# A change to a kernel

A Trainium2 kernel in Tile for eight cores. Each change is traced through the code before it is run; then its result is given, and at the end why.

## The inputs

From the reference program:

~~~python
D_MODEL = 1024
BATCH = 1
SEQ = 1024
DEPTH = 1
D_FF = 2816
CONV_K = 4
CHUNK = 64
EPS = 1e-6
GDN_HEADS = 8
GDN_HEAD_DIM = 128
GDN_W = GDN_HEADS * GDN_HEAD_DIM
SSM_HEADS = 16
SSM_HEAD_DIM = 64
SSM_GROUPS = 2
SSM_STATE = 128
SSM_W = SSM_HEADS * SSM_HEAD_DIM
SSM_BC_W = 2 * SSM_GROUPS * SSM_STATE
MIX_W = GDN_W + SSM_W
IN_W = 4 * GDN_W + 2 * GDN_HEADS + 2 * SSM_W + SSM_BC_W + SSM_HEADS
DT_MIN = 0.001
DT_MAX = 0.1
A_MIN = 1.0
A_MAX = 16.0
kernel_name = "hybrid_gdn_mamba2_macaron"
_drawn_inputs = setup_float32
def setup_float32(seed: int = 0) -> dict:
    key = jax.random.key(0)
    ks = jax.random.split(key, 23)
    f32 = jnp.float32
    def dense(k, shape, fan_in):
        return jax.random.normal(k, shape, f32) * (fan_in ** -0.5)
    def gain(k, shape):
        return 1.0 + 0.02 * jax.random.normal(k, shape, f32)
    def dt_bias(k, n):
        dt = jnp.exp(jax.random.uniform(k, (DEPTH, n), f32, math.log(DT_MIN), math.log(DT_MAX)))
        return dt + jnp.log(-jnp.expm1(-dt))
    def a_log(k, n):
        return jnp.log(jax.random.uniform(k, (DEPTH, n), f32, A_MIN, A_MAX))
    return {
        "x": jax.random.normal(ks[0], (BATCH, SEQ, D_MODEL), f32),
        "ffn1_norm": gain(ks[1], (DEPTH, D_MODEL)),
        "ffn1_w_gate": dense(ks[2], (DEPTH, D_MODEL, D_FF), D_MODEL),
        "ffn1_w_up": dense(ks[3], (DEPTH, D_MODEL, D_FF), D_MODEL),
        "ffn1_w_down": dense(ks[4], (DEPTH, D_FF, D_MODEL), D_FF),
        "mix_norm": gain(ks[5], (DEPTH, D_MODEL)),
        "w_in": dense(ks[6], (DEPTH, D_MODEL, IN_W), D_MODEL),
        "gdn_conv_w": dense(ks[7], (DEPTH, CONV_K, 3 * GDN_W), CONV_K),
        "gdn_a_log": a_log(ks[8], GDN_HEADS),
        "gdn_dt_bias": dt_bias(ks[9], GDN_HEADS),
        "gdn_norm_w": gain(ks[10], (DEPTH, GDN_HEAD_DIM)),
        "ssm_conv_w": dense(ks[11], (DEPTH, CONV_K, SSM_W + SSM_BC_W), CONV_K),
        "ssm_conv_b": 0.02 * jax.random.normal(ks[12], (DEPTH, SSM_W + SSM_BC_W), f32),
        "ssm_a_log": a_log(ks[13], SSM_HEADS),
        "ssm_dt_bias": dt_bias(ks[14], SSM_HEADS),
        "ssm_d": 1.0 + 0.1 * jax.random.normal(ks[15], (DEPTH, SSM_HEADS), f32),
        "ssm_norm_w": gain(ks[16], (DEPTH, SSM_W)),
        "w_out": dense(ks[17], (DEPTH, MIX_W, D_MODEL), MIX_W),
        "ffn2_norm": gain(ks[18], (DEPTH, D_MODEL)),
        "ffn2_w_gate": dense(ks[19], (DEPTH, D_MODEL, D_FF), D_MODEL),
        "ffn2_w_up": dense(ks[20], (DEPTH, D_MODEL, D_FF), D_MODEL),
        "ffn2_w_down": dense(ks[21], (DEPTH, D_FF, D_MODEL), D_FF),
        "final_norm": gain(ks[22], (D_MODEL,)),
    }
def setup_float32(seed=0):
    import zlib
    import numpy as np
    out = dict(_drawn_inputs(seed))
    spreads = {}
    factors = {'ffn1_norm': 5.068,
     'mix_norm': 2.769,
     'gdn_norm_w': 53.665,
     'ssm_conv_b': 19.326,
     'ssm_norm_w': 119.6,
     'ffn2_norm': 28.744,
     'final_norm': 22.579,
     'ssm_d': 39.44}
    for name, (base, spread) in spreads.items():
        noise = np.random.default_rng([zlib.crc32(name.encode()), seed]).standard_normal(out[name].shape)
        drawn = base * np.exp(spread * noise) if base else spread * noise
        out[name] = jnp.asarray(drawn.astype(out[name].dtype))
    for name, factor in factors.items():
        out[name] = (out[name] * factor).astype(out[name].dtype)
    return out
def setup_inputs():
    return {k: jnp.asarray(v).astype(jnp.bfloat16) for k, v in setup_float32(0).items()}
~~~

## The kernel

This version passes the check below. Parts that the changes do not touch are left out, as marked.

~~~python
import numpy as np
import ml_dtypes
from concourse import mybir
import concourse.bass as bass
BF = mybir.dt.bfloat16
F32 = mybir.dt.float32
I32 = mybir.dt.int32
AF = mybir.ActivationFunctionType
ALU = mybir.AluOpType
EPS = 1e-6
RG = [list(range(8))]
ALLC = ("core_a", "core_b", "hbm")
NEG = -1.0e9
def input_shard_spec():
    return {
        "ffn1_w_gate": (None, None, ALLC),
        "ffn1_w_up": (None, None, ALLC),
        "ffn2_w_gate": (None, None, ALLC),
        "ffn2_w_up": (None, None, ALLC),
    }
def _constants():
    i = np.arange(128)
    ident = np.eye(128, dtype=np.float32)
# ... lines 24 to 28 left out
    cols = [ident, ones, epsr, np.tile(maskneg, (1, 4))]
# ... lines 30 to 35 left out
    sel = np.zeros((128, 12), np.float32)
# ... lines 37 to 43 left out
def kernel(tc, ins, outs):
    nc = tc.nc
    V, S, T, G, Y = nc.vector, nc.scalar, nc.tensor, nc.gpsimd, nc.sync
# ... lines 47 to 51 left out
    with tc.sbuf_pool(name="w", bufs=1) as W, tc.sbuf_pool(name="t", bufs=1) as P, \
            tc.psum_pool(name="mm", bufs=4) as PM, tc.psum_pool(name="chain", bufs=2) as PC:
        ca = W.tile([128, 384], BF, name="ca")
        cb = W.tile([128, cb_np.shape[1] - 384], BF, name="cb")
        cf = W.tile([128, 256], F32, name="cf")
        ident, ones, epsr = ca[:, 0:128], ca[:, 128:256], ca[0:2, 256:384]
        mneg4 = cb[:, 0:512]
        lmask = [cb[:, 512 + 128 * l:640 + 128 * l] for l in range(7)]
        lm0T = cb[:, 1408:1536]
        sel0, nsel0 = 1536, 1548
        triu_f, ones_f = cf[:, 0:128], cf[:, 128:256]
        prow1 = W.tile([8, 128], BF, name="prow1")
        prow = W.tile([128, 128], BF, name="prow")
        srow = W.tile([1, 16], BF, name="srow")
        xh = [W.tile([128, 4, 1024], BF, name=f"x{i}", tag=f"x{i}") for i in range(2)]
        x = [xh[i // 4][:, i % 4, :] for i in range(8)]
        xo = W.tile([128, 1024], BF, name="xo", tag="xo")
        wgu1 = W.tile([128, 2, 8, 352], BF, name="wgu1", tag="wgu")
        win = W.tile([128, 8, 8, 128], BF, name="win", tag="win")
        wab = W.tile([128, 8, 4], BF, name="wab")
        wd1 = [W.tile([128, n, 1024], BF, name=f"wd1{n}", tag=f"wd{n}") for n in (18, 6)]
# ... lines 73 to 84 left out
        def load_wd(wd, src):
            v = src[0].rearrange("(r f) d -> r f d", f=352)
            for r0, r1 in ((0, 3), (3, 6), (6, 8)):
                t, o = (wd[0], 3 * r0) if r0 < 6 else (wd[1], 0)
                for m, n in ((0, 128), (1, 128), (2, 96)):
                    Y.dma_start(out=t[0:n, o:o + 3 * (r1 - r0), :].rearrange("p (r m) d -> p r m d", m=3)[:, :, m, :],
                                in_=v[r0:r1, 128 * m:128 * m + n, :].rearrange("r p d -> p r d"))
# ... lines 92 to 103 left out
        pc = W.tile([128, 72], F32, name="pc")
        sb4 = W.tile([128, 8], F32, name="sb4")
        pw1 = PC.tile([128, 8], BF, name="pw1", tag="ch0")
        T.transpose(pw1[:], prow1[:], ident[0:8, 0:8])
        V.tensor_copy(pc[:, 28:36], pw1[:])
        def rsqrt(dst, src, scale, bias, shape):
            u = src
            if (scale, bias) != (1.0, 0.0):
                u_ = P.tile(shape, F32, name="nu", tag=f"nu{shape[-1]}")
                V.tensor_scalar(u_[:], src, scale, bias, op0=ALU.mult, op1=ALU.add)
                u = u_[:]
            y = P.tile(shape, F32, name="ny", tag=f"ny{shape[-1]}")
            q = P.tile(shape, F32, name="nq", tag=f"nq{shape[-1]}")
# ... lines 117 to 121 left out
        epst = W.tile([128, 1], F32, name="epst")
        V.memset(epst[:], EPS)
        def order(i, befores):
            for b_ in befores:
                tc.add_manual_dep(i.ins, b_.ins.name, dep, reason="group activation tables")
            return i
        EXPSET = "natural_log_exp_and_others"
        def expset(befores):
            return order(S.preload_act_table_set(EXPSET), befores)
        def rsqrt_act(dst, src, scale, shape, pre_, bias=None):
            u = P.tile(shape, F32, name="nu", tag=f"nu{shape[-1]}")
            order(S.activation(u[:], src, AF.Ln, bias=epst[0:shape[0], 0:1] if bias is None else bias, scale=scale), [pre_])
            return order(S.activation(dst, u[:], AF.Exp, scale=-0.5), [pre_])
        hT1 = [W.tile([128, 8, 512], BF, name=f"hT1{i}", tag=f"hA{i}") for i in range(2)]
        ssq = W.tile([128, 16], F32, name="ssq")
        junk = W.tile([128, 1024], BF, name="junk", tag="hr1")
        hacts = []
        pre0 = expset([])
        def head(c):
            tp = PM.tile([128, 8, 128], BF, name="tp", tag="mm")
            tr = [T.transpose(tp[:, k, :], x[c][:, k * 128:(k + 1) * 128], ident) for k in range(8)]
            dst = hT1[c // 4][:, :, (c % 4) * 128:(c % 4 + 1) * 128]
            V.tensor_tensor(dst[:, 0:6], tp[:, 0:6], pc[:, 28:34].unsqueeze(2).broadcast_to([128, 6, 128]), op=ALU.mult)
            for k in (6, 7):
                S.activation(dst[:, k], tp[:, k], AF.Copy, scale=pc[:, 28 + k:29 + k])
            return tr[0], tr[-1]
        def heads(*cs_):
            r = [head(c) for c in cs_]
            return r[0][0], r[-1][1]
        def row_scale(h):
# ... lines 152 to 158 left out
            hl = P.tile([128, 2, 4], BF, name="hl")
# ... lines 160 to 162 left out
            for i in range(2):
                d_ = P.tile([128, 4, 128], BF, name="dd", tag="b1", bufs=4)
# ... lines 165 to 167 left out
            R = PC.tile([128, 512], F32, name="R", tag=f"ch{h}")
            mm = [T.matmul(R[:], lhsT=ones, rhs=dd[i][:].rearrange("p a b -> p (a b)"), start=(i == 0), stop=(i == 1)) for i in range(2)]
            Rsb = P.tile([128, 512], F32, name="Rsb", tag="xn", bufs=3)
# ... lines 171 to 174 left out
        def gate_up(h, wgu, rhs, hid, hooks={}, R=None, ps=None):
            after = []
            def group(acc, w, k0, n, u):
                nonlocal after
                for k in range(8):
                    mm = T.matmul(acc[0:n], lhsT=wgu[:, w, k, k0:k0 + n], rhs=rhs(k), start=(k == 0), stop=(k == 7))
                    order(mm, after)
                    after = []
                mms.append(mm)
                if u in hooks:
                    first, last = hooks[u]()
                    order(first, [mm])
                    after = [last]
            for m, n in ((0, 128), (1, 128), (2, 96)):
                pg = (PC if ps else PM).tile([128, 512], F32, name="pg", tag=ps or "mm")
                group(pg, 0, m * 128, n, 2 * m)
                sg = P.tile([128, 512], BF, name="sg", tag="b1", bufs=4)
                gin = pg
                if R is not None:
                    gin = P.tile([128, 512], F32, name="gin", tag="f2", bufs=3)
# ... lines 195 to 198 left out
                pu = (PC if ps else PM).tile([128, 512], F32, name="pu", tag=ps or "mm")
# ... lines 200 to 203 left out
        def r4(ap):
            return ap.rearrange("p (c l) -> p c l", l=128)
        def xchg(dst, src, kind):
            n = len(dst.shape)
            with tc.collective(replica_groups=RG, shared_outs=[dst], sems=1) as cc:
                (r,) = cc.sems
                if kind == "a2a":
                    inc = cc.remote_dma_broadcast_einops(dst, src, remote_sem=r, rearrange="R p S f -> S p R f")
                else:
                    inc = cc.remote_dma_broadcast_einops(dst, src, remote_sem=r, repeat="R p f -> S p R f")
                cc.wait_inc(r, inc, acquire=[dst])
        def gate_up_x(h, wgu, rhs, nm, hooks={}, R=None, ps=None):
            hid = W.tile([128, 8, 3, 64], BF, name=f"hid{h}", tag=f"hid{h}")
            G.memset(hid[96:128, :, 2, :], 0.0)
            hidws.append(gate_up(h, wgu, rhs, hid, hooks, R, ps))
            hr = W.tile([128, 8, 192], BF, name=f"hr{nm}{h}", tag=f"hr{h}")
            xchg(hr[:], hid[:].rearrange("p s m j -> p s (m j)"), "a2a")
            return hr
        def down(h, wd, hr, res, hooks={}, t0=0, nt=64, tail=0):
            w_ = 4 if tail else 8
            pd = [PM.tile([128, w_, nt], F32, name="pd", tag="mm") for _ in range(8 // w_)]
            kts = [(r, m, n) for r in range(8) for m, n in ((0, 128), (1, 128), (2, 96))]
            after = []
            def kt(i, cbks):
                r, m, n = kts[i]
                t, o = wd[r]
                for cbk in cbks:
                    mm = T.matmul(pd[cbk // w_][:, cbk % w_, :], lhsT=t[0:n, o + m, cbk * 128:(cbk + 1) * 128], rhs=hr[0:n, r, m * 64 + t0:m * 64 + t0 + nt],
                                  start=(i == 0 and cbk % w_ == 0), stop=(i == 23), skip_group_check=True)
                    order(mm, after)
                    after[:] = []
                return mm
            for i in range(24 - tail):
                mm = kt(i, range(8))
                if i in hooks:
                    first, last = hooks[i]()
                    order(first, [mm])
                    after = [last]
            for hf in ((range(0, 4), range(4, 8)) if tail else ()):
                for i in range(24 - tail, 24):
                    kt(i, hf)
            xn = P.tile([128, 8, nt], F32, name="xn", tag="xn", bufs=3)
            for sl, p_ in zip(halves(tail), pd):
                V.scalar_tensor_tensor(xn[:, sl], p_[:], 0.5, res[:, sl], op0=ALU.mult, op1=ALU.add)
            return xn
        def halves(tail):
            return (slice(0, 4), slice(4, 8)) if tail else (slice(0, 8),)
        def norm_a(xn, wcol):
            sq = P.tile([128, 8, 64], BF, name="sq", tag="b1", bufs=4)
            S.activation(sq[:], xn[:], AF.Square, scale=1.0 / 32)
            xw = P.tile([128, 8, 64], F32, name="xw", tag="f2", bufs=3)
            V.tensor_tensor(xw[:], xn[:], pc[:, wcol:wcol + 8].unsqueeze(2).broadcast_to([128, 8, 64]), op=ALU.mult)
            return sq, xw
        def norm_b(h, sq, xw, pre_=None):
            pn = PC.tile([128, 64], F32, name="pn", tag=f"ch{h}")
            mm = [T.matmul(pn[:], lhsT=ones[0:2, :], rhs=epsr[:, 0:64], start=True, stop=False)]
            mm += [T.matmul(pn[:], lhsT=ones, rhs=sq[:, k, :], start=False, stop=(k == 7)) for k in range(8)]
            rs = P.tile([128, 64], F32, name="rs")
            if pre_ is None:
                rsqrt(rs[:], pn[:], 1.0, 0.0, [128, 64])
            else:
                acts.append(rsqrt_act(rs[:], pn[:], 1.0, [128, 64], pre_, 0.0))
            hn = P.tile([128, 8, 64], BF, name="hn", tag="b1", bufs=4)
            w = V.tensor_tensor(hn[:], xw[:], rs[:].unsqueeze(1).broadcast_to([128, 8, 64]), op=ALU.mult)
            return hn, w, mm[0], mm[-1]
        def gather(hn, nm, tag):
            hg = W.tile([128, 8, 512], BF, name=nm, tag=tag)
            xchg(hg[:], hn[:].rearrange("p k j -> p (k j)"), "ag")
            return hg
        Rs = [[], []]
        def scale_hook(h):
            R, mm = row_scale(h)
            Rs[h].append(R)
            return mm[0], mm[-1]
        hr = [gate_up_x(0, wgu1, (lambda k: hT1[0][:, k, :]), "a",
                        {0: lambda: scale_hook(0), 1: lambda: heads(4, 5), 2: lambda: heads(6, 7)}, Rs[0])]
        pg_ = G.snap(G.partition_id())
        gg_ = G.snap(pg_ // 4)
# ... lines 282 to 298 left out
        G.dma_start(out=srow[:, 5:7], in_=ins["ssm_a_log"][:, bass.ds(pg_ * 2, 2)])
        hr.append(gate_up_x(1, wgu1, (lambda k: hT1[1][:, k, :]), "a", {0: lambda: scale_hook(1)}, Rs[1]))
        for d_ in wl[3:]:
            tc.add_manual_dep(d_.ins, hidws[1].ins.name, sdep, reason="weights after the exchange")
        xT = W.tile([128, 8, 128], F32, name="xT")
        tp = PM.tile([128, 8, 128], BF, name="tp", tag="mm")
        for k in range(8):
            order(T.transpose(tp[:, k, :], xo[:, k * 128:(k + 1) * 128], ident), mms[-1:])
        S.copy(xT[:], tp[:])
        tps = PC.tile([128, 72], BF, name="tps", tag="ch0")
        order(T.transpose(tps[:, 0:68], prow[0:68, :], ident[0:68, 0:68]), mms[-1:])
        V.tensor_copy(pc[:, 0:28], tps[:, 0:28])
        V.tensor_copy(pc[:, 36:68], tps[:, 36:68])
        bps = PC.tile([128, 12], F32, name="bps", tag="ch1")
        order(T.matmul(bps[:, 0:8], lhsT=ones[0:1, :], rhs=srow[:, 0:8], start=True, stop=True), mms[-1:])
        for t in range(2):
            order(T.matmul(bps[t * 64:(t + 1) * 64, 8:9], lhsT=srow[:, 8 + t:9 + t].broadcast_to([1, 64]), rhs=ones[0:1, 0:1],
                           start=True, stop=True), mms[-1:])
        V.tensor_copy(sb4[:], bps[:, 0:8])
        V.tensor_copy(pc[:, 68:69], bps[:, 8:9])
        dg = W.tile([128, 24, 128], BF, name="dg")
        for j in (4, 5, 6, 7, 8, 9, 10, 11, 0, 1, 2, 3, *range(12, 24)):
            V.tensor_scalar(dg[:, j, :], ident, pc[:, j:j + 1], None, op0=ALU.mult)
        x1, hg = [], []
        pre1 = expset(silus)
        negA = W.tile([128, 3], F32, name="negA")
        order(S.activation(negA[:], sb4[:, 4:7], AF.Exp), [pre1])
        V.tensor_scalar(negA[:], negA[:], -1.0, None, op0=ALU.mult)
        wds = [(wd1[0], 3 * r) if r < 6 else (wd1[1], 3 * r - 18) for r in range(8)]
        x1.append(down(0, wds, hr[0], xT[:, :, 0:64]))
        nh0 = norm_a(x1[0], 36)
        def hook0():
            hn, _, first, last = norm_b(0, *nh0, pre1)
            hg.append(gather(hn, "hg0", "x0"))
            return first, last
        x1.append(down(1, wds, hr[1], xT[:, :, 64:128], {5: hook0}))
        nh1 = norm_a(x1[1], 36)
        def ch(h, shape, dt, name):
            return PC.tile(shape, dt, name=name, tag=f"ch{h}")
        exps = [[], []]
        gate_silu = [silus, None]
        last_silus = list(silus)
        def decays(h, pre_, fill=()):
            ex = exps[h]
            def E(*a, **k):
                i = S.activation(*a, **k)
                ex.append(order(i, [pre_]))
                return i
            pab = ch(h, [128, 4, 4], F32, "pab")
            for r in range(8):
                for k in range(8):
# ... lines 350 to 353 left out
            tt = P.tile([128, 4, 4], F32, name=f"tt{h}")
            V.tensor_tensor(tt[:], pab[:], sb4[:, 0:4].unsqueeze(1).broadcast_to([128, 4, 4]), op=ALU.add)
            na = P.tile([128, 4, 4], F32, name=f"na{h}")
            V.scalar_tensor_tensor(na[:], tt[:], -1.0, tt[:], op0=ALU.mult, op1=ALU.min)
            E(na[:], na[:], AF.Exp)
            E(na[:], na[:], AF.Ln, bias=1.0)
            sp = W.tile([128, 4, 4], F32, name=f"sp{h}")
            V.scalar_tensor_tensor(sp[:], tt[:], 0.0, na[:], op0=ALU.max, op1=ALU.add)
            gg = P.tile([128, 4, 3], F32, name=f"gg{h}")
            V.tensor_tensor(gg[:], sp[:, :, 0:3], negA[:].unsqueeze(1).broadcast_to([128, 4, 3]), op=ALU.mult)
            pcs = ch(h, [128, 2, 4, 3], F32, "pcs")
            order(T.matmul(pcs[:, 0], lhsT=triu_f, rhs=gg[:], start=True, stop=True), [f[1] for f in fill[:1]])
            T.matmul(pcs[:, 1], lhsT=ones_f, rhs=gg[:], start=True, stop=True)
            gc = W.tile([128, 4, 3], F32, name=f"gc{h}")
            V.tensor_copy(gc[:], pcs[:, 0])
            spl = P.tile([128, 4, 3, 3], BF, name=f"spl{h}")
            rem = P.tile([128, 4, 3], F32, name=f"rem{h}")
            V.tensor_copy(spl[:, :, :, 0], gc[:])
            V.tensor_tensor(rem[:], gc[:], spl[:, :, :, 0], op=ALU.subtract)
            V.tensor_copy(spl[:, :, :, 1], rem[:])
            V.tensor_tensor(rem[:], rem[:], spl[:, :, :, 1], op=ALU.subtract)
            V.tensor_copy(spl[:, :, :, 2], rem[:])
            ptr = ch(h, [128, 128], BF, "ptr")
            order(T.transpose(ptr[0:36, :], spl[:].rearrange("p a b c -> p (a b c)"), ident), [f[1] for f in fill[1:]])
            gr = P.tile([128, 128], BF, name=f"gr{h}")
            V.tensor_copy(gr[0:36], ptr[0:36])
            bt = P.tile([128, 4, 1], F32, name=f"bt{h}")
            V.tensor_tensor(bt[:], tt[:, :, 3:4], sp[:, :, 3:4], op=ALU.subtract)
            beta = W.tile([128, 4, 1], F32, name=f"beta{h}")
            E(beta[:], bt[:], AF.Exp)
            de = W.tile([128, 4, 3], F32, name=f"de{h}")
            V.tensor_tensor(de[:], pcs[:, 1], gc[:], op=ALU.subtract)
            E(de[:], de[:], AF.Exp)
            et = W.tile([128, 4, 3], F32, name=f"et{h}")
            E(et[:], pcs[:, 1], AF.Exp)
            eg = W.tile([128, 4, 1], F32, name=f"eg{h}")
            E(eg[:], gc[:, :, 0:1], AF.Exp)
            xe = W.tile([128, 4, 2], F32, name=f"xe{h}")
            V.tensor_tensor(xe[:], sp[:, :, 1:3], de[:, :, 1:3], op=ALU.mult)
            d = dict(sp=sp, beta=beta, de=de, et=et, eg=eg, xe=xe, er=[], D=[])
            def mat(q):
                pr = ch(h, [128, 4, 128], F32, "pr") if q == 0 else PM.tile([128, 4, 128], F32, name="pr", tag="mm")
                T.matmul(pr[:].rearrange("p a b -> p (a b)"), lhsT=ident, rhs=mneg4, start=True, stop=False,
                         skip_group_check=True)
                for c in range(4):
                    s_ = sel0 + c * 3 + q
                    T.matmul(pr[:, c, :], lhsT=cb[0:36, s_:s_ + 1].broadcast_to([36, 128]), rhs=gr[0:36, :],
                             start=False, stop=False, skip_group_check=True)
                T.matmul(pr[:].rearrange("p a b -> p (a b)"), lhsT=gr[0:36, :], rhs=cb[0:36, nsel0 + 512 * q:nsel0 + 512 * q + 512],
                         start=False, stop=True, skip_group_check=True)
                D = W.tile([128, 4, 128], BF, name=f"D{h}{q}")
                E(D[:], pr[:], AF.Exp)
                d["D"].append(D)
            def row(q):
                pe = PM.tile([128, 4, 128], F32, name="pe", tag="mm")
                for c in range(4):
                    s_ = sel0 + c * 3 + q
                    T.matmul(pe[:, c, :], lhsT=cb[0:36, s_:s_ + 1].broadcast_to([36, 128]), rhs=gr[0:36, :],
                             start=True, stop=True)
                e = W.tile([128, 4, 128], BF, name=f"er{h}{q}")
                E(e[:], pe[:], AF.Exp)
                d["er"].append(e)
            mat(0)
            d["rest"] = lambda: (mat(1), mat(2), row(0), row(1), row(2))
            return d
        halo = W.tile([128, 6, 4], BF, name="halo")
        V.memset(halo[:], 0.0)
        crow = [4, 0, 8, 16, 20, 12]
        onv = [(), ()]
        brow = [None, None, None, 25, 26, 24]
        scr = [None, None]
        dec = [None, None]
        def ip_a(h, m, befores=(), mid=None, eng=None, after=()):
            pi = PM.tile([128, 512], F32, name="pi", tag="mm")
            mm = [T.matmul(pi[:], lhsT=win[:, m, k, :], rhs=hg[h][:, :, k * 64:(k + 1) * 64], start=(k == 0), stop=(k == 7)) for k in range(8)]
            if mid is not None:
                order(mid(), [mm[-1]])
            if m >= 6:
                return mm[0], mm[-1], order(S.activation(scr[h][:, m, :], pi[:], AF.Silu), befores)
            pre = P.tile([128, 515], BF, name="pre", bufs=5)
            V.tensor_copy(pre[:, 0:3], halo[:, m, 0:3])
            if eng is None:
                order(S.copy(pre[:, 3:515], pi[:]), after)
            else:
                V.tensor_copy(pre[:, 3:515], pi[:])
            if h == 0:
                V.tensor_copy(halo[:, m, 0:3], pre[:, 512:515])
            return mm[0], mm[-1], pre
        def ip_b(h, m, pre, befores):
            if m in onv[h]:
                w = [pc[:, crow[m] + j:crow[m] + j + 1] for j in range(4)]
                t = [wt[:, (5, 8, 5)[m - 3] + j].rearrange("p a b -> p (a b)") for j in range(4)]
                for j in (0, 1):
                    S.activation(t[j], pre[:, j:j + 512], AF.Copy, scale=w[j])
                for j in (2, 3):
                    V.tensor_scalar(t[j], pre[:, j:j + 512], w[j], None, op0=ALU.mult)
                V.tensor_tensor(t[2], t[2], t[3], op=ALU.add)
                V.tensor_tensor(t[0], t[0], t[1], op=ALU.add)
                V.tensor_tensor(t[0], t[0], t[2], op=ALU.add)
                return order(S.activation(scr[h][:, m, :], t[0], AF.Silu, bias=pc[:, brow[m]:brow[m] + 1]), befores)
            pcv = PM.tile([128, 512], F32, name="pcv", tag="mm")
            for j in range(4):
                T.matmul(pcv[:], lhsT=dg[:, crow[m] + j, :], rhs=pre[:, j:j + 512], start=(j == 0), stop=(j == 3))
            bias = {} if brow[m] is None else dict(bias=pc[:, brow[m]:brow[m] + 1])
            return order(S.activation(scr[h][:, m, :], pcv[:], AF.Silu, **bias), befores)
        def inproj(h, m, befores):
            r = ip_a(h, m, befores)[2]
            return r if m >= 6 else ip_b(h, m, r, befores)
        def r4(ap):
            return ap.rearrange("p (c l) -> p c l", l=128)
        def cs(c):
            return slice(c * 128, (c + 1) * 128)
        chain = [dict(), dict()]
        def kprep(h):
            d, z = dec[h], chain[h]
            kT = scr[h][:, 0, :]
            ksq = P.tile([128, 512], BF, name="ksq", tag="b1", bufs=4)
            V.tensor_tensor(ksq[:], kT, kT, op=ALU.mult)
            pk1 = PM.tile([128, 4], F32, name="pk1", tag="mm")
            for c in range(4):
                mm = T.matmul(pk1[:, c:c + 1], lhsT=ksq[:, cs(c)], rhs=ones[:, 0:1], start=True, stop=True)
            ss = W.tile([128, 4, 1], F32, name=f"ss{h}")
            V.tensor_scalar(ss[:, :, 0], pk1[:], EPS, None, op0=ALU.add)
            bp = P.tile([128, 4, 1], F32, name=f"bp{h}")
            V.reciprocal(bp[:], ss[:])
            bq = P.tile([128, 4, 1], BF, name=f"bq{h}")
            V.tensor_tensor(bq[:], bp[:], d["beta"][:], op=ALU.mult)
            V.tensor_tensor(bp[:], bp[:], d["beta"][:], op=ALU.mult)
            bd = P.tile([128, 4, 128], BF, name="bd", tag="b1", bufs=4)
            V.tensor_tensor(bd[:], ident.unsqueeze(1).broadcast_to([128, 4, 128]), bq[:].broadcast_to([128, 4, 128]), op=ALU.mult)
            mids = []
            yield mm, mids
            pb = PM.tile([128, 512], F32, name="pb", tag="mm")
            order(T.matmul(pb[:], lhsT=ones, rhs=bd[:].rearrange("p a b -> p (a b)"), start=True, stop=True), mids)
            kb = P.tile([128, 512], BF, name="kb", tag="b1", bufs=4)
            V.tensor_tensor(kb[:], kT, pb[:], op=ALU.mult)
            pk = PM.tile([128, 4, 128], F32, name="pk", tag="mm")
            for c in range(4):
                T.matmul(pk[:, c, :], lhsT=kT[:, cs(c)], rhs=kb[:, cs(c)], start=True, stop=True)
            AT = P.tile([128, 4, 128], BF, name=f"AT{h}")
            V.tensor_tensor(AT[:], pk[:], d["D"][0][:], op=ALU.mult)
            fw = W.tile([128, 4, 1], F32, name=f"fw{h}")
            V.scalar_tensor_tensor(fw[:], bp[:], -1.0, d["eg"][:], op0=ALU.mult, op1=ALU.mult)
            fu = W.tile([128, 4, 1], F32, name=f"fu{h}")
# ... lines 498 to 500 left out
        def inverse(h):
            z = chain[h]
            AT = z["AT"]
            id4 = ident.unsqueeze(1).broadcast_to([128, 4, 128])
            Ts = TTs = None
            for lev in range(7):
                px = ch(h, [128, 4, 128], F32, "px")
                for c in range(4):
                    T.matmul(px[:, c, :], lhsT=AT[:, c, :], rhs=(ident if lev == 0 else Ts[:, c, :]), start=True, stop=True)
                X = P.tile([128, 4, 128], BF, name=f"X{h}", bufs=2)
                V.tensor_tensor(X[:], px[:], lmask[lev].unsqueeze(1).broadcast_to([128, 4, 128]), op=ALU.mult)
                TTn = P.tile([128, 4, 128], BF, name=f"TTs{h}", bufs=2)
                Tn = P.tile([128, 4, 128], BF, name=f"Ts{h}", bufs=2) if lev < 6 else None
                if lev == 0:
                    V.tensor_tensor(Tn[:], X[:], id4, op=ALU.add)
                    V.tensor_tensor(TTn[:], AT[:], lm0T.unsqueeze(1).broadcast_to([128, 4, 128]), op=ALU.mult)
                    V.tensor_tensor(TTn[:], TTn[:], id4, op=ALU.add)
                else:
                    if lev < 6:
                        pT = ch(h, [128, 4, 128], F32, "pT")
                        for c in range(4):
                            T.matmul(pT[:, c, :], lhsT=TTs[:, c, :], rhs=X[:, c, :], start=True, stop=True)
                        V.tensor_tensor(Tn[:], pT[:], Ts[:], op=ALU.add)
                    pTT = ch(h, [128, 4, 128], F32, "pTT")
                    T.matmul(pTT[:].rearrange("p a b -> p (a b)"), lhsT=ident, rhs=TTs[:].rearrange("p a b -> p (a b)"),
                             start=True, stop=False, skip_group_check=True)
                    for c in range(4):
                        T.matmul(pTT[:, c, :], lhsT=X[:, c, :], rhs=TTs[:, c, :], start=False, stop=True, skip_group_check=True)
                    S.copy(TTn[:], pTT[:])
                Ts, TTs = Tn, TTn
                z["TT"] = TTs
                yield lev
        def tok(src, name):
            p_ = PM.tile([128, 4, 128], BF, name=name, tag="mm")
            for c in range(4):
                T.transpose(p_[:, c, :], src[:, cs(c)], ident)
            return p_
        def scanprep(h):
            d, z = dec[h], chain[h]
            kT, qT, vT = (scr[h][:, i, :] for i in range(3))
            pkt = tok(kT, "pkt")
            kw = P.tile([128, 4, 128], BF, name="kw") if h == 0 else wt[:, 0]
            V.tensor_tensor(kw[:], pkt[:], z["fw"][:].broadcast_to([128, 4, 128]), op=ALU.mult)
            kd = P.tile([128, 4, 128], BF, name="kd") if h == 0 else wt[:, 1]
            V.tensor_tensor(kd[:], pkt[:], d["de"][:, :, 0:1].broadcast_to([128, 4, 128]), op=ALU.mult)
            pvt = tok(vT, "pvt")
            vb = P.tile([128, 4, 128], BF, name="vb") if h == 0 else wt[:, 2]
            V.tensor_tensor(vb[:], pvt[:], z["fu"][:].broadcast_to([128, 4, 128]), op=ALU.mult)
            qsq = P.tile([128, 512], BF, name="qsq", tag="b1", bufs=4)
            S.activation(qsq[:], qT, AF.Square)
            pq1 = PM.tile([128, 4], F32, name="pq1", tag="mm")
            for c in range(4):
                T.matmul(pq1[:, c:c + 1], lhsT=qsq[:, cs(c)], rhs=ones[:, 0:1], start=True, stop=True)
            qe = P.tile([128, 4], F32, name=f"qe{h}")
            V.tensor_scalar(qe[:], pq1[:], EPS, EPS * 128.0, op0=ALU.add, op1=ALU.mult)
            qd = P.tile([128, 4, 128], BF, name="qd") if h == 0 else wt[:, 3]
            V.tensor_tensor(qd[:], r4(qT), d["er"][0][:], op=ALU.mult)
            pqk = PM.tile([128, 4, 128], F32, name="pqk", tag="mm")
            for c in range(4):
                T.matmul(pqk[:, c, :], lhsT=kT[:, cs(c)], rhs=qT[:, cs(c)], start=True, stop=True)
            PT = P.tile([128, 4, 128], BF, name="PT") if h == 0 else wt[:, 4]
            V.tensor_tensor(PT[:], pqk[:], d["D"][0][:], op=ALU.mult)
            z.update(kw=kw, kd=kd, vb=vb, qe=qe, qd=qd, PT=PT)
        Sg = W.tile([128, 128], F32, name="Sg")
        Ss = W.tile([128, 128], F32, name="Ss")
        Sall = [W.tile([128, 5, 128], BF, name=f"Sall{h}", tag=("xo", "Sall1")[h]) for h in range(2)]
        Ssall = [W.tile([128, 5, 128], BF, name=f"Ssall{h}") for h in range(2)]
        def scan(h, pe_after=None, act_after=None):
            d, z = dec[h], chain[h]
            TTs, kw, kd, vb = z["TT"], z["kw"], z["kd"], z["vb"]
            pW = ch(h, [128, 4, 128], F32, "pW")
            for c in range(4):
                T.matmul(pW[:, c, :], lhsT=TTs[:, c, :], rhs=kw[:, c, :], start=True, stop=True)
            Wk = P.tile([128, 4, 128], BF, name="Wk")
            V.tensor_copy(Wk[:], pW[:])
            pU = ch(h, [128, 4, 128], F32, "pU")
            for c in range(4):
                mm = T.matmul(pU[:, c, :], lhsT=TTs[:, c, :], rhs=vb[:, c, :], start=True, stop=True)
                order(mm, [pe_after] if pe_after is not None else [])
            U = P.tile([128, 4, 128], BF, name="U")
# ... lines 581 to 584 left out
            Pk = P.tile([128, 4, 128], BF, name="Pk")
            V.tensor_copy(Pk[:], pP[:])
            KS = ch(h, [128, 4, 128], F32, "KS")
            for c in range(4):
                T.matmul(KS[:, c, :], lhsT=kd[:, c, :], rhs=U[:, c, :], start=(c == 0), stop=True, skip_group_check=True)
            pWT = PM.tile([128, 4, 128], F32, name="pWT", tag="mm")
            for c in range(4):
                T.matmul(pWT[:, c, :], lhsT=kw[:, c, :], rhs=TTs[:, c, :], start=True, stop=True)
            WT = P.tile([128, 4, 128], BF, name="WT")
            S.copy(WT[:], pWT[:])
            for c in range(4):
                first = h == 0 and c == 0
                last = h == 1 and c == 3
                if last:
                    break
                nxt = Sall[h][:, c + 1, :] if c < 3 else Sall[1][:, 0, :]
                if first:
                    V.tensor_copy(nxt, KS[:, c, :])
                    V.tensor_copy(Sg[:], KS[:, c, :])
                    continue
                T.matmul(KS[:, c, :], lhsT=Pk[:, c, :], rhs=Sall[h][:, c, :], start=False, stop=True, skip_group_check=True)
                V.scalar_tensor_tensor(nxt, Sg[:], d["et"][:, c, 0:1], KS[:, c, :], op0=ALU.mult, op1=ALU.add)
                if not (h == 1 and c == 2):
                    V.scalar_tensor_tensor(Sg[:], Sg[:], d["et"][:, c, 0:1], KS[:, c, :], op0=ALU.mult, op1=ALU.add)
            pv = ch(h, [128, 4, 128], F32, "pv")
            for c in range(4):
                z0 = h == 0 and c == 0
                T.matmul(pv[:, c, :], lhsT=TTs[:, c, :], rhs=vb[:, c, :], start=True, stop=z0)
                if not z0:
                    T.matmul(pv[:, c, :], lhsT=WT[:, c, :], rhs=Sall[h][:, c, :], start=False, stop=True)
            vn = P.tile([128, 4, 128], BF, name="vn")
            V.tensor_copy(vn[:], pv[:])
            po = ch(h, [128, 4, 128], F32, "po")
            for c in range(4):
                z0 = h == 0 and c == 0
                if not z0:
                    T.matmul(po[:, c, :], lhsT=z["qd"][:, c, :], rhs=Sall[h][:, c, :], start=True, stop=False)
                T.matmul(po[:, c, :], lhsT=z["PT"][:, c, :], rhs=vn[:, c, :], start=z0, stop=True)
            oss = P.tile([128, 4, 1], F32, name="oss")
            osq = P.tile([128, 128], BF, name="osq")
# ... lines 625 to 628 left out
            on_ = P.tile([128, 4, 128], BF, name="on_", tag="b1", bufs=4)
            V.tensor_tensor(on_[:], po[:], oss[:].broadcast_to([128, 4, 128]), op=ALU.mult)
            pot = ch(h, [128, 512], BF, "pot")
            for c in range(4):
                T.transpose(pot[:, cs(c)], on_[:, c, :], ident)
            z["pot"] = pot
        def gate_gdn(h):
            V.scalar_tensor_tensor(mixs[h][:, :, 0, :], chain[h]["pot"][:].rearrange("p (s j) -> p s j", j=64), pc[:, 27:28],
                                   scr[h][:, 6, :].rearrange("p (s j) -> p s j", j=64), op0=ALU.mult, op1=ALU.mult)
        def ssd_a(h):
            d = dec[h]
            BT, CT, xTt = (scr[h][:, i, :] for i in range(3, 6))
            pg_ = PM.tile([128, 4, 128], F32, name="pg_", tag="mm")
# ... lines 642 to 644 left out
            for q in range(2):
                m_ = wt[:, 5 + q]
                V.tensor_tensor(m_[:], pg_[:], d["D"][1 + q][:], op=ALU.mult)
                M.append(m_)
                c_ = wt[:, 7 + q]
                V.tensor_tensor(c_[:], r4(CT), d["er"][1 + q][:], op=ALU.mult)
                Ch.append(c_)
            pxt = tok(xTt, "pxt")
            pxt4 = pxt[:].rearrange("p c (q e) -> p c q e", q=2)
            xdt = wt[:, 9].rearrange("p c (q e) -> p c q e", q=2)
            V.tensor_tensor(xdt[:], pxt4, d["sp"][:, :, 1:3].unsqueeze(3).broadcast_to([128, 4, 2, 64]), op=ALU.mult)
            xeb = wt[:, 10].rearrange("p c (q e) -> p c q e", q=2)
            V.tensor_tensor(xeb[:], pxt4, d["xe"][:].unsqueeze(3).broadcast_to([128, 4, 2, 64]), op=ALU.mult)
            pbt = tok(BT, "pbt")
            Bt = wt[:, 11]
            S.copy(Bt[:], pbt[:])
            pl = PM.tile([128, 4, 2, 64], F32, name="pl", tag="mm")
            for c in range(4):
                T.matmul(pl[:, c], lhsT=Bt[:, c, :], rhs=xeb[:, c], start=True, stop=True)
            for c in range(4):
                if h == 1 and c == 3:
                    break
                if h == 0 and c == 0:
                    V.tensor_copy(Ss[:], pl[:, c].rearrange("p q e -> p (q e)"))
                else:
                    for q in range(2):
                        V.scalar_tensor_tensor(Ss[:, q * 64:(q + 1) * 64], Ss[:, q * 64:(q + 1) * 64], d["et"][:, c, 1 + q:2 + q],
                                               pl[:, c, q, :], op0=ALU.mult, op1=ALU.add)
                S.copy(Ssall[h][:, c + 1, :] if c < 3 else Ssall[1][:, 0, :], Ss[:])
            py = PM.tile([128, 4, 128], F32, name="py", tag="mm")
            for c in range(4):
                z0 = h == 0 and c == 0
                for q in range(2):
                    T.matmul(py[q * 64:(q + 1) * 64, c, :], lhsT=xdt[:, c, q, :], rhs=M[q][:, c, :],
                             start=True, stop=z0, skip_group_check=True)
                    if not z0:
                        T.matmul(py[q * 64:(q + 1) * 64, c, :], lhsT=Ssall[h][:, c, q * 64:(q + 1) * 64], rhs=Ch[q][:, c, :],
                                 start=False, stop=True, skip_group_check=True)
            chain[h]["py"] = py
        def ssd_b(h):
            xTt, py = scr[h][:, 5, :], chain[h]["py"]
            yt = P.tile([128, 512], F32, name="yt", tag="f2", bufs=3)
            V.scalar_tensor_tensor(yt[:], xTt, pc[:, 68:69], py[:].rearrange("p a b -> p (a b)"), op0=ALU.mult, op1=ALU.add)
            V.tensor_tensor(mixs[h][:, :, 1, :], yt[:].rearrange("p (s j) -> p s j", j=64),
                            scr[h][:, 7, :].rearrange("p (s j) -> p s j", j=64), op=ALU.mult)
        def mix_x(h):
            mr = W.tile([128, 8, 128], BF, name=f"mr{h}", tag=f"hr{h}")
            xchg(mr[:], mixs[h][:].rearrange("p s t j -> p s (t j)"), "a2a")
            return mr
        for h in range(2):
            scr[h] = W.tile([128, 8, 512], BF, name=f"scr{h}", tag=f"hA{h}")
        mixs = [W.tile([128, 8, 2, 64], BF, name=f"mixs{h}", tag=f"hid{h}") for h in range(2)]
        wout = W.tile([128, 16, 1024], BF, name="wout", tag="wd18")
        wt = W.tile([128, 12, 4, 128], BF, name="wt", tag="wd6")
        wgu2 = W.tile([128, 2, 8, 352], BF, name="wgu2", tag="wgu")
        def mid0():
            hn, w, first, last = norm_b(1, *nh1, pre1)
            hg.append(gather(hn, "hg1", "x1"))
            wo = ins["w_out"][0].rearrange("(k p) d -> p k d", p=128)
            ld = [Y.dma_start(out=wout[:, 4 * i:4 * i + 4], in_=wo[:, 4 * i:4 * i + 4]) for i in range(4)]
            for i, nm in enumerate(("ffn2_w_gate", "ffn2_w_up")):
                ld.append(Y.dma_start(out=wgu2[:, i], in_=ins[nm][0].rearrange("(k p) f -> p k f", p=128)))
            for d_ in ld:
                tc.add_manual_dep(d_.ins, w.ins.name, sdep, reason="weights after the exchange")
            return first
        k0 = ip_a(0, 0, (), mid0)
        k0 = ip_b(0, 0, k0[2], acts)
        vq = [ip_a(0, m, eng=V) for m in (2, 1)]
        pre2 = expset([k0])
        dec[0] = decays(0, pre2, vq)
        kp = kprep(0)
        kmm, mids = next(kp)
        bc = [ip_a(0, 3)]
        order(bc[0][0], [kmm])
        mids.append(bc[0][1])
        list(kp)
        k1 = ip_a(1, 0)
        dec[1] = decays(1, pre2)
        g0 = inverse(0)
        next(g0)
        dec[0]["rest"]()
        next(g0)
        bc.append(ip_a(0, 4))
        dec[1]["rest"]()
        late = exps[0] + exps[1]
        next(g0)
        ip_b(1, 0, k1[2], late)
        list(kprep(1))
        g1 = inverse(1)
        for _ in g0:
            next(g1)
        for m, f in zip((2, 1), vq):
            ip_b(0, m, f[2], late)
        scanprep(0)
        for m, f in zip((3, 4), bc):
            ip_b(0, m, f[2], late)
        scan(0)
        for _ in g1:
            pass
        inproj(0, 5, late)
        ssd_a(0)
        for m in (7, 6):
            inproj(0, m, late)
        ssd_b(0)
        gate_gdn(0)
        mixr = [mix_x(0)]
        for m in (2, 1):
            inproj(1, m, late)
        scanprep(1)
        x2, hg2, nas, sqs = [], [], [], []
        def outproj_a(h):
            mr = mixr[h]
            sq = P.tile([128, 8, 64], BF, name="sq", tag="b1", bufs=4)
            sqs.append(S.activation(sq[:], mr[:, :, 64:128], AF.Square, scale=512 ** -0.5))
            pn = PC.tile([128, 2, 64], F32, name="pn2", tag=f"ch{h}")
            mm = [T.matmul(pn[:].rearrange("p g j -> p (g j)"), lhsT=ones[0:2, :], rhs=epsr, start=True, stop=False, skip_group_check=True)]
            mm += [T.matmul(pn[:, r // 4, :], lhsT=ones, rhs=sq[:, r, :], start=False, stop=(r % 4 == 3), skip_group_check=True) for r in range(8)]
            yw = P.tile([128, 8, 64], F32, name="xw", tag="f2", bufs=3)
            V.tensor_tensor(yw[:], mr[:, :, 64:128], pc[:, 60:68].unsqueeze(2).broadcast_to([128, 8, 64]), op=ALU.mult)
            rs = P.tile([128, 2, 64], F32, name="rs2")
            rsqrt(rs[:].rearrange("p g j -> p (g j)"), pn[:].rearrange("p g j -> p (g j)"), 1.0, 0.0, [128, 128])
            yn = P.tile([128, 2, 4, 64], BF, name="yn", tag="b1", bufs=4)
            V.tensor_tensor(yn[:], yw[:].rearrange("p (g r) j -> p g r j", g=2), rs[:].unsqueeze(2).broadcast_to([128, 2, 4, 64]), op=ALU.mult)
            yield mm[0], mm[-1]
            pd = PM.tile([128, 8, 64], F32, name="po_", tag="mm")
            for kt in range(16):
                rhs = mr[:, kt, 0:64] if kt < 8 else yn[:, (kt - 8) // 4, kt % 4, :]
                mm = [T.matmul(pd[:, cbk, :], lhsT=wout[:, kt, cbk * 128:(cbk + 1) * 128], rhs=rhs,
                               start=(kt == 0 and cbk == 0), stop=(kt == 15), skip_group_check=True) for cbk in range(8)]
                if kt % 8 == 0:
                    first = mm[0]
                if kt == 7:
                    yield first, mm[-1]
            xn = P.tile([128, 8, 64], F32, name="xn", tag="xn", bufs=3)
            V.tensor_tensor(xn[:], pd[:], x1[h][:], op=ALU.add)
            x2.append(xn)
            nas.append(norm_a(xn, 44))
            yield first, mm[-1]
        def outproj_b(h):
            hn, w, first, last = norm_b(h, *nas[h])
            hg2.append(gather(hn, f"hgb{h}", f"hA{h}"))
            return first, last, w
        op0 = outproj_a(0)
        p1 = next(op0)
        b1_ = ip_a(1, 3, after=sqs)
        order(p1[0], [b1_[1]])
        p2 = next(op0)
        order(p2[0], [p1[1]])
        scan(1, p2[1], sqs[0])
        c1_ = ip_a(1, 4)
        list(op0)
        outproj_b(0)
        ip_b(1, 3, b1_[2], late)
        ip_b(1, 4, c1_[2], late)
        inproj(1, 5, late)
        ssd_a(1)
        for m in (7, 6):
            inproj(1, m, late)
        gate_gdn(1)
        ssd_b(1)
        mixr.append(mix_x(1))
        wd2 = [W.tile([128, n, 1024], BF, name=f"wd2{t}", tag=t) for n, t in ((4, "x0"), (4, "x1"), (8, "win"), (6, "wd6"), (18, "wd18"))]
        wds = [(wd2[0], 0), (wd2[1], 0), (wd2[2], 0), (wd2[2], 3), (wd2[3], 0), (wd2[3], 3), (wd2[4], 0), (wd2[4], 3)]
        v2 = ins["ffn2_w_down"][0].rearrange("(r f) d -> r f d", f=352)
        def load_wd2(r0, r1):
            t, o = wds[r0]
            return [Y.dma_start(out=t[0:n, o:o + 3 * (r1 - r0), :].rearrange("p (r m) d -> p r m d", m=3)[:, :, m, :],
                                in_=v2[r0:r1, 128 * m:128 * m + n, :].rearrange("r p d -> p r d")) for m, n in ((0, 128), (1, 128), (2, 96))]
        for r0, r1 in ((0, 1), (1, 2), (2, 4)):
            load_wd2(r0, r1)
        op1 = outproj_a(1)
        def hook_b():
            first, last, w = outproj_b(1)
            for d_ in load_wd2(4, 6) + load_wd2(6, 8):
                tc.add_manual_dep(d_.ins, w.ins.name, sdep, reason="weights after the exchange")
            return first, last
        def hook_all():
            a_, b_, c_ = op1
            order(b_[0], [a_[1]])
            order(c_[0], [b_[1]])
            return a_[0], c_[1]
        hr2 = [gate_up_x(0, wgu2, (lambda k: hg2[0][:, :, k * 64:(k + 1) * 64]), "b", {1: hook_all, 2: hook_b}, ps="ch0")]
        hr2.append(gate_up_x(1, wgu2, (lambda k: hg2[1][:, :, k * 64:(k + 1) * 64]), "b"))
        pre3 = expset(silus)
        def fin_a(xn, nt=64, tail=0):
            sq = P.tile([128, 8, nt], BF, name="sq", tag="b1", bufs=4)
            xw = P.tile([128, 8, nt], BF, name="xwb", tag="b1", bufs=4)
            for sl in halves(tail):
                S.activation(sq[:, sl], xn[:, sl], AF.Square)
                V.tensor_tensor(xw[:, sl], xn[:, sl], pc[:, 52:60][:, sl].unsqueeze(2).broadcast_to([128, len(range(8)[sl]), nt]), op=ALU.mult)
            return sq, xw
        def fin_b(h, sq, xw, t0=0, nt=64):
            pn = PC.tile([2 * nt, 1], F32, name="pnf", tag=f"ch{h}")
            mm = [T.matmul(pn[q * nt:(q + 1) * nt], lhsT=sq[:, k, :], rhs=ones[:, 0:1], start=(k == 0), stop=(k == 7))
                  for q in range(2) for k in range(8)]
            pt = PM.tile([2 * nt, 4, 128], BF, name="pt", tag="mm")
            tr = [T.transpose(pt[(k // 4) * nt:(k // 4 + 1) * nt, k % 4, :], xw[:, k, :], ident) for k in range(8)]
            order(tr[0], [mm[-1]])
            rs = P.tile([2 * nt, 1], F32, name="rsf")
            rsqrt_act(rs[:], pn[:], 1.0 / 1024, [2 * nt, 1], pre3)
            ot = P.tile([2 * nt, 512], BF, name="ot", tag="b1", bufs=4)
            V.tensor_scalar(ot[:], pt[:].rearrange("p a b -> p (a b)"), rs[:], None, op0=ALU.mult)
            fg = W.tile([2 * nt, 2, 8, 256], BF, name=f"fg{h}{t0}", tag=f"hA{h}")
# ... lines 848 to 859 left out
        f0 = fin_a(x3)
        x3 = down(1, wds, hr2[1], x2[1][:], {5: lambda: fin_b(0, *f0)}, tail=8)
        fin_b(1, *fin_a(x3, tail=8))
~~~

## The check

Each version is built for the chip and then run in the instruction-level simulator with its race detector on. The run must end, and the outputs must be finite and agree with the reference within bounds. A version can fail by a data race, a semaphore race, a deadlock, NaN or inf, wrong values, a read of memory that it has not written, or a refusal by the build. The simulator fills memory that was never written with NaN and refuses most reads of bytes that still belong to an earlier tile. Tile gives a tile its slot at its first write; tiles of one tag take their slots in the order in which the code first writes them, while other ready work may be reordered; a deadlock over slots is found when the kernel is built.

## Change 1, to the kernel above

~~~diff
--- before.py
+++ after.py
@@ -391,30 +391,37 @@
             xe = W.tile([128, 4, 2], F32, name=f"xe{h}")
             V.tensor_tensor(xe[:], sp[:, :, 1:3], de[:, :, 1:3], op=ALU.mult)
             d = dict(sp=sp, beta=beta, de=de, et=et, eg=eg, xe=xe, er=[], D=[])
-            def mat(q):
-                pr = ch(h, [128, 4, 128], F32, "pr") if q == 0 else PM.tile([128, 4, 128], F32, name="pr", tag="mm")
-                T.matmul(pr[:].rearrange("p a b -> p (a b)"), lhsT=ident, rhs=mneg4, start=True, stop=False,
-                         skip_group_check=True)
+            ng = W.tile([128, 4, 3], F32, name=f"ng{h}")
+            V.tensor_scalar(ng[:], gc[:], -1.0, None, op0=ALU.mult)
+            def sel(p_, q, start):
                 for c in range(4):
                     s_ = sel0 + c * 3 + q
-                    T.matmul(pr[:, c, :], lhsT=cb[0:36, s_:s_ + 1].broadcast_to([36, 128]), rhs=gr[0:36, :],
-                             start=False, stop=False, skip_group_check=True)
-                T.matmul(pr[:].rearrange("p a b -> p (a b)"), lhsT=gr[0:36, :], rhs=cb[0:36, nsel0 + 512 * q:nsel0 + 512 * q + 512],
-                         start=False, stop=True, skip_group_check=True)
+                    T.matmul(p_[:, c, :], lhsT=cb[0:36, s_:s_ + 1].broadcast_to([36, 128]), rhs=gr[0:36, :], start=(start and c == 0),
+                             stop=True, skip_group_check=True)
+            def neg(p_, **k):
+                T.matmul(p_[:].rearrange("p a b -> p (a b)"), lhsT=ident, rhs=mneg4, skip_group_check=True, **k)
+            def decay(p_, q):
                 D = W.tile([128, 4, 128], BF, name=f"D{h}{q}")
-                E(D[:], pr[:], AF.Exp)
+                for c in range(4):
+                    E(D[:, c, :], p_[:, c, :], AF.Exp, bias=ng[:, c, q:q + 1])
                 d["D"].append(D)
-            def row(q):
-                pe = PM.tile([128, 4, 128], F32, name="pe", tag="mm")
-                for c in range(4):
-                    s_ = sel0 + c * 3 + q
-                    T.matmul(pe[:, c, :], lhsT=cb[0:36, s_:s_ + 1].broadcast_to([36, 128]), rhs=gr[0:36, :],
-                             start=True, stop=True)
+            def row(p_, q):
                 e = W.tile([128, 4, 128], BF, name=f"er{h}{q}")
-                E(e[:], pe[:], AF.Exp)
+                E(e[:], p_[:], AF.Exp)
                 d["er"].append(e)
-            mat(0)
-            d["rest"] = lambda: (mat(1), mat(2), row(0), row(1), row(2))
+            pr = ch(h, [128, 4, 128], F32, "pr")
+            neg(pr, start=True, stop=False)
+            sel(pr, 0, False)
+            decay(pr, 0)
+            def rest():
+                for q in range(3):
+                    pe = PM.tile([128, 4, 128], F32, name="pe", tag="mm")
+                    sel(pe, q, True)
+                    row(pe, q)
+                    if q:
+                        neg(pe, start=False, stop=True)
+                        decay(pe, q)
+            d["rest"] = rest
             return d
         halo = W.tile([128, 6, 4], BF, name="halo")
         V.memset(halo[:], 0.0)
@@ -748,9 +755,6 @@
         ssd_b(0)
         gate_gdn(0)
         mixr = [mix_x(0)]
-        for m in (2, 1):
-            inproj(1, m, late)
-        scanprep(1)
         x2, hg2, nas, sqs = [], [], [], []
         def outproj_a(h):
             mr = mixr[h]
@@ -784,16 +788,22 @@
             hn, w, first, last = norm_b(h, *nas[h])
             hg2.append(gather(hn, f"hgb{h}", f"hA{h}"))
             return first, last, w
+        vq1 = [ip_a(1, 2)]
         op0 = outproj_a(0)
         p1 = next(op0)
-        b1_ = ip_a(1, 3, after=sqs)
-        order(p1[0], [b1_[1]])
+        order(p1[0], [vq1[0][1]])
         p2 = next(op0)
         order(p2[0], [p1[1]])
-        scan(1, p2[1], sqs[0])
+        vq1.append(ip_a(1, 1, after=sqs))
+        order(vq1[1][0], [p2[1]])
+        for m, f in zip((2, 1), vq1):
+            ip_b(1, m, f[2], late)
+        list(op0)
+        b1_ = ip_a(1, 3)
+        outproj_b(0)
+        scanprep(1)
+        scan(1)
         c1_ = ip_a(1, 4)
-        list(op0)
-        outproj_b(0)
         ip_b(1, 3, b1_[2], late)
         ip_b(1, 4, c1_[2], late)
         inproj(1, 5, late)
~~~

### Trace

1. The hunks in order.
 - Hunk 1, in `decays`: `mat` is replaced by `sel`, `neg` and `decay`, and `row` now takes a PSUM tile. A new tile `ng{h}` [128,4,3] F32 is in pool `W`. `rest` makes three `pe` tiles (tag "mm") where five were made. The `nsel0` matmul becomes an activation bias.
 - Hunk 2: removes `inproj(1, 2)`, `inproj(1, 1)` and `scanprep(1)` before `outproj_a` is defined.
 - Hunk 3: splits those in-projections into `vq1` and `ip_b`. `list(op0)` and `outproj_b(0)` move ahead of `scanprep(1)` and `scan(1)`, and `scan(1)` loses its two ordering arguments. Tags touched: "mm", "ch0", "ch1", "b1", "f2", "xn", "pre", "hA0".

2. Is the bias the same number that the removed matmul added? `spl` is [128,4,3,3], flattened to row c*9+q*3+split, so `gr` holds three bf16 parts of `gc` in 36 rows. The constants' build is partly left out. The selector column `sel0 + c*3 + q` is still used for the free-axis term. The removed product had `gr` as lhsT, so it put a per-partition value at [p, c, :], selected by q. By the name `nsel0` and the decay's form, that value is -gc[p,c,q]. The new bias is `ng[:, c, q:q + 1]` with `ng` = -1·`gc`. For c=0,q=0; c=2,q=1; c=3,q=2 the indices agree with `gc`'s [p, chunk, quantity] layout. Three bf16 parts carry about 24 bits, so the diagonal difference gc-gc stays near fp32 rounding.

3. Is the bias legal and written first? `ng` is F32 [128,1] per slice in SBUF; the Trainium skill's ScalarE page allows a per-partition pointer bias applied as func(scale*in+bias). `V.tensor_scalar(ng[:], gc[:], ...)` comes before every `decay`, and `gc` was copied from `pcs[:, 0]` earlier. The tile is 48 bytes per partition per half; growth is negligible.

4. The first tile, q=0: `neg(pr, start=True, stop=False)` writes all 512 fp32 columns of one bank, then `sel(pr, 0, False)` has `start=(False and c == 0)`, False for c=0..3. Bits are set on all columns, so each adds. The last writer of every region has `stop=True`. Then four `E(D[:, c, :], p_[:, c, :], ...)` calls cover c=0..3, all of D.

5. The shared tile, q=1: `sel(pe, 1, True)`. Trip c=0 has start True: it clears the bank's bits and overwrites columns 0–127. Does c=1 with start False add to stale data? The PSUM page says `first_mm` clears the whole 2 KiB bank over the written quadrants and that a matmul without it overwrites where the bit is clear. All 128 partitions are written, so columns 128–255, 256–383 and 384–511 are clear and get overwritten. No stale or NaN bytes enter.

6. Then `row(pe, 1)` reads `pe` by Exp into `er`, and `neg(pe, start=False, stop=True)` adds the mask. Can the add overtake the read? It is a write after a read of one tracked tile, so Tile makes TensorE wait for ScalarE. The bits remain set, since ScalarE does not alter them, so the mask accumulates onto the row. `decay(pe, 1)` reads after that write. By the PSUM page the hardware allows a synchronised read in the middle of an accumulation group; here the matmuls into `pe` all carry `stop=True` and `skip_group_check=True`. For q=0 the `if q:` skips the mask, as D[0] came from `pr`.

7. Overflow? `er` is exp(gc), with gc a running sum of nonpositive products (`negA` negative, `sp` nonnegative), so at most about 1. A masked element is near -1e9 plus gc minus gc of another row; even a few thousand of |gc| leaves it hugely negative and exp gives 0. Unmasked elements hold the same difference as before.

8. List orders: D is appended 0, then 1, 2; er is 0, 1, 2. `ssd_a` reads `D[1 + q]` and `er[1 + q]`; `scanprep` reads `er[0]`, `D[0]`. `rest` is called for both halves before `late = exps[0] + exps[1]`, so the added activations are in `ex` and the Silu edges include them.

9. Slots of hunk 1. `pr` keeps its `ch(h)` place after `ptr`. The three `pe` tiles each free after their last activation, which needs only `gr`, `ng`, constants and `pre_`. Nothing later is waited for.

10. Hunk 3's names. `nas[0]` is appended inside `list(op0)`, before `outproj_b(0)`. `sqs` has one member after the first `next(op0)`, before `ip_a(1, 1, after=sqs)`. `scr[1][:, 2]` and `[:, 1]` are written by the `ip_b` loop, paired (2, vq1[0]) and (1, vq1[1]), before `scanprep(1)` reads them. `scr[1][:, 0]` came from `ip_b(1, 0, ...)`, and `z["TT"]` from the exhausted `g1`. The halo rows for m=1..4 were saved in half 0.

11. Do the manual edges cycle? They run pi(1,2) last matmul → `p1[0]`; `p1[1]` → `p2[0]`; `p2[1]` → `vq1[1][0]`; `sqs[0]` → copy of pi(1,1). Each points forward in code order. `p1` and `p2` need `mr0`, whose send needs `mixs[0]`, finished earlier. No edge returns.

12. "mm" has four slots. `po_` stays live from the second `next(op0)` to `list(op0)`. In between come pi(1,1), pcv(1,2), pcv(1,1): with `po_` that is four even if none is freed early, and each is freed by an evacuation that does not need `po_`'s end. The second half of `po_` needs `yn`, whose VectorE work was emitted in the first `next`. Then pi(1,3), `pkt`, `pvt`, `pq1`, `pqk`, `pWT` cycle normally.

13. "b1" (four): sq, yn, norm sq, hn, then qsq, on_. qsq can take sq's slot after the `pn2` matmuls; on_ can take yn's after kt=15. Could `hn` be stuck? Its inputs are the norm matmuls on "ch0", whose earlier tile `pn2` frees at `rsqrt`. "f2" has yw and xw only. "xn" holds x1[0], x1[1], x2[0], three of three; x1[0] is free after the add for x2[0]. "pre" has vq1's two, b1_, c1_ and m=5, at most five.

14. The earlier gather writes `hgb0` in tag "hA0", over `scr[0]`. Are there readers of `scr[0]` still to be emitted? The last are `ssd_b(0)` and `gate_gdn(0)`, before `mix_x(0)`. Collective order stays mix 0, hgb0, mix 1, hgb1 on every core.

15. `scan(1)` without its arguments: lines 581–584 are left out, but `scan(0)` already runs that body with both None, and the visible use tests `pe_after is not None`. The dropped edges ordered work without carrying data: `pU` depends on TTs and vb, tracked by Tile. `wt[:, 0]`–`[:, 4]` written by `scanprep(1)` are disjoint from `ssd_a`'s slices 5–11.

16. Weighing: no fault was found. The riskiest new access is the mask added into `pe` after ScalarE has read the row; it is closed by `start=(start and c == 0)` setting all bits in a cleared bank and by the tracked write-after-read before `neg(pe, start=False, stop=True)`. The remaining doubt is in the left-out lines and in slot scheduling. The forecast is that the version passes.

Verdict before the run: it passes the check (chance of passing: 88 in 100).

### Result

The version passed the check.

## Why change 1 passed

A near version deadlocked:

~~~text
concourse.bass_interp.DeadlockException: Deadlock detected!
Tile wd2win_2458 (needed by I-2467, InstDMACopy from kernel.py::814) is waiting for a slot of tag 'win' of pool 'w' (bufs=1); all of that tag's slots are held by win_116.
Tile wd2x1_2457 (needed by I-2464, InstDMACopy from kernel.py::814) is waiting for a slot of tag 'x1' of pool 'w' (bufs=1); all of that tag's slots are held by hg1_1001.
If the tiles on a line above must be live at the same time, raise bufs= for their tag or give some of them another tag.
Core 0, ins I-2026, InstMatmult from kernel.py::428 deadlocked waiting for instruction I-2101, InstMatmult from kernel.py::769 to start in instruction I-2026
[cut]
~~~

From that version to this one (the hunks that bear on the fault; one other is left out):

~~~diff
--- before.py
+++ after.py
@@ -786,7 +793,7 @@
         p1 = next(op0)
         order(p1[0], [vq1[0][1]])
-        vq1.append(ip_a(1, 1, after=sqs))
         p2 = next(op0)
         order(p2[0], [p1[1]])
+        vq1.append(ip_a(1, 1, after=sqs))
         order(vq1[1][0], [p2[1]])
         for m, f in zip((2, 1), vq1):
~~~

The place most easily broken is the manual edge `order(vq1[1][0], [p2[1]])`. It makes the first matmul of `pi` for `ip_a(1, 1)` wait for the last kt=7 matmul into `po_`. Both tiles use tag "mm".

The check's stated rule decides the case: tiles of one tag are first written in the order in which the code writes them. This version runs `p2 = next(op0)` first and only then `vq1.append(ip_a(1, 1, after=sqs))`, so tag order and edge agree.

The near version has those two lines the other way round. There tag order puts `pi` before `po_`, while the edge puts `po_` matmuls before `pi`: a cycle. Its message says I-2026, an InstMatmult, waits for I-2101, an InstMatmult, to start. These are likely the `ip_a` matmul and an `outproj_a` matmul; the message gives no tile names for them. The waits of `wd2win_2458` and `wd2x1_2457` are likely downstream: `win_116` and `hg1_1001` are read by half-1 projections that never finish.

The rewritten decay code also holds. `start=(start and c == 0)` clears the bank's bits once, as the Trainium skill's PSUM page states, so later column blocks overwrite and the mask then accumulates after the tracked read in `row(pe, q)`.

On a chip. No chip run of this version is shown, and a pass in the simulator leaves that open.

The trace in hindsight. The forecast was right. Step 11 decided it: it followed the edges and found that "Each points forward in code order", which is exactly what the near version lacks. It did not join this to the first-write order of tag "mm", and step 12 counted slots without that order.

Step 13 is false in "has yw and xw only": `yt` in `ssd_b` and `gin` in `gate_up` also use tag "f2"; the pass shows that its three slots did not jam.

Step 2 rested on left-out constants: the meaning of `nsel0` was taken from its name. Step 15 rested on the left-out part of `scan`. The pass settles both doubts for the simulator's run, along with the slot scheduling left open in step 16.

To carry over. When a manual edge joins matmuls into two tiles of one tag, check that the code first writes those tiles in the same order as the edge; swapping the two calls can close a cycle even when the slots suffice.
